# A change to a kernel

A Trainium2 kernel in Tile. Each change is traced through the code before it is run; then its result is given, and at the end why.

## The inputs

From the reference program:

~~~python
D_MODEL = 1024
BATCH = 1
SEQ = 256
DEPTH = 2
GRID_W = 64
CTX_LEN = 256
EPS = 1e-6
ROPE_BASE = 10000.0
ATTN_BLOCK = 128
A_HEADS = 4
A_DK = 128
A_DV = 128
A_WIDTH = A_HEADS * A_DK
HGRN_CHUNK = 16
B_HEADS = 4
B_HALF = 64
B_DV = 2 * B_HALF
B_WIDTH = B_HEADS * B_DV
EVEN_IN = 5 * A_WIDTH + 3 * B_WIDTH
C_HEADS = 16
C_KV_HEADS = 4
C_HEAD_DIM = 64
C_WINDOW = 128
ODD_IN = (C_HEADS + 2 * C_KV_HEADS) * C_HEAD_DIM
N_EXPERTS = 16
N_GROUPS = 4
EXPERTS_PER_GROUP = N_EXPERTS // N_GROUPS
TOP_K = 2
D_EXPERT = 1024
MOE_BLOCK = 128
N_EVEN = (DEPTH + 1) // 2
N_ODD = DEPTH // 2
F32 = jnp.float32
DEPTH_2 = 1
D_MIX = D_MODEL
ATTN_HEADS = 4
QK_NOPE_DIM = 128
QK_ROPE_DIM = 64
QK_HEAD_DIM = QK_NOPE_DIM + QK_ROPE_DIM
V_HEAD_DIM = 128
ATTN_WIDTH = ATTN_HEADS * V_HEAD_DIM
Q_LORA_RANK = 256
KV_LORA_RANK = 128
ROPE_THETA = 10000.0
Q_BLOCK = 128
LRU_WIDTH = D_MIX - ATTN_WIDTH
LRU_HEADS = 4
LRU_BLOCK = LRU_WIDTH // LRU_HEADS
CONV_WIDTH = 4
LRU_C = 8.0
D_FF_EXPERT = 256
def setup_inputs(seed=0):
    out = dict(first_inputs(seed))
    for name, value in second_inputs(seed + 1).items():
        if name != "x":
            out[name + "_2"] = value
    return out
def setup_inputs(seed=0):
    import zlib
    import numpy as np
    out = dict(_drawn_inputs(seed))
    spreads = {}
    factors = {'norm_mix_g': 2.769,
     'hgrn_lb_logits': 8.0,
     'hgrn_onorm_g': 4.229,
     'diff_subln_g': 3.317,
     'swa_sink': 64.0,
     'norm1_g_2': 3.122,
     'q_a_norm_2': 7.214,
     'kv_a_norm_2': 3.458,
     'q_norm_2': 8.0,
     'k_norm_2': 8.0,
     'lru_ba_2': 27.114,
     'lru_bx_2': 8.0,
     'attn_out_norm_2': 14.962,
     'lru_out_norm_2': 15.319,
     'b_router_group_2': 18.319,
     'b_router_expert_2': 27.913,
     'conv_b_2': 2.985,
     'norm2_g_2': 5.454}
    for name, (base, spread) in spreads.items():
        noise = np.random.default_rng([zlib.crc32(name.encode()), seed]).standard_normal(out[name].shape)
        drawn = base * np.exp(spread * noise) if base else spread * noise
        out[name] = __import__('jax').numpy.asarray(drawn.astype(out[name].dtype))
    for name, factor in factors.items():
        out[name] = (out[name] * factor).astype(out[name].dtype)
    return out
~~~

## The kernel

This version passes the check below. Parts that the changes do not touch are left out, as marked.

~~~python
import itertools
from contextlib import ExitStack
import numpy as np
import concourse.bass as bass
from concourse import mybir
from concourse.ap import AP
F32 = mybir.dt.float32
F32R = mybir.dt.float32r
BF16 = mybir.dt.bfloat16
I32 = mybir.dt.int32
U8 = mybir.dt.uint8
AF = mybir.ActivationFunctionType
# ... lines 13 to 16 left out
P = 128
D = 1024
KT = 8
# ... lines 20 to 29 left out
V_AB = 160
NVEC = 119, 176
NVR = 3
C_ID, C_TRI, C_SEL, C_GW, C_EW, C_TOK, C_E0 = 0, 128, 256, 258, 262, 294, 296
C_RK, C_LOW4, C_LOW8, C_ROW = 328, 344, 360, 424
NCST = 440
# ... lines 36 to 38 left out
PLAN = (96, 64, 96, 32) + (96, 64, 96, 64) + (96, 96, 64, 96) + (96, 64, 96, 64)
# ... lines 40 to 45 left out
def _consts():
# ... lines 47 to 58 left out
    half = 32
    inv = (1.0 / (np.float32(10000.0) ** (np.arange(0, half, 2, dtype=np.float32) / np.float32(half)))).astype(np.float32)
    ar = (t // 64).astype(np.float32)[:, None] * inv
    ac = (t % 64).astype(np.float32)[:, None] * inv
    ang = np.concatenate([ar, ar, ac, ac], -1).astype(np.float32)
    cs = np.cos(ang.astype(np.float64)).astype(np.float32).T
    sn = np.sin(ang.astype(np.float64)).astype(np.float32).T
# ... lines 66 to 84 left out
    for rank, i in enumerate(place):
        c[:, C_RK + i] = rank
        c[:, C_ROW + rank] = sum(PLAN[:i]) - sum(PLAN) % -P
    for col, n in ((C_LOW4, 4), (C_LOW8, 8)):
        c[:, col:col + n * n] = np.tri(n, n, -1).reshape(-1)
# ... lines 90 to 94 left out
    e[:, D_HM:D_HM + 1024] = m.reshape(P, 1024)
# ... lines 96 to 118 left out
        p, k, c = i
        h = KT // 2
        if isinstance(k, slice):
            return self.t[k.start // h][p, k.start % h:k.start % h + k.stop - k.start, c]
        return self.t[k // h][p, k % h, c]
class K:
    caps = (PLAN, 64, PLAN2)
    def __init__(self, tc, ins, out):
# ... lines 127 to 133 stand in the diff
    def t(self, pool, shape, tag, dt=F32, **kw):
        self.n += 1
        return pool.tile(list(shape), dt, name=f"{tag}_{self.n}", tag=tag, **kw)
    def pool(self, st, **kw):
        return st.enter_context(self.tc.tile_pool(**kw))
    def w2(self, pool, shape, dt=F32):
        return self.t(self.B or pool, shape, "w2", dt, bufs=self.nw2)
    def w4(self, pool, shape, dt=F32):
        return self.t(pool, shape, "w4", dt, bufs=self.nw4)
# ... lines 143 to 151 left out
    def setup(self, ctx, pages):
        tc, nc, I = self.tc, self.nc, self.I
        self.const = self.pool(ctx, name="const", bufs=1)
        self.pg = self.pool(ctx, name="pg", bufs=pages)
        self.npg = pages
        self.sm = self.pool(ctx, name="sm", bufs=4)
        cst = self.cst = self.const.tile([P, NCST], F32, name="cst")
        nc.sync.dma_start(out=cst, in_=I["cst"])
        self.idn = cst[:, C_ID:C_ID + P]
        self.late = self.pool(ctx, name="late", bufs=1, reuse_waits="tile")
        self.xs = Tokens([self.const.tile([P, 2, D], F32, name="xs"), self.t(self.late, [P, 2, D], "pg")])
        self.ones_b = self.const.tile([P, P], BF16, name="ones_b")
        nc.vector.memset(self.ones_b, 1.0)
        self.tri_b = self.const.tile([P, P], BF16, name="tri_b")
        nc.vector.tensor_copy(self.tri_b, cst[:, C_TRI:C_TRI + P])
        self.wn = 0
        self.nh = self.const.tile([P, 8], F32, name="nh")
        nc.vector.memset(self.nh, -0.5)
    def vectors(self, ps, vr):
        nc = self.nc
        nc.scalar.dma_start(out=vr, in_=self.I["vecs"].rearrange("(a p) n -> p a n", a=NVR))
        tp = self.t(ps, [P, NVR, P], "tp")
        for i in range(NVR):
            nc.tensor.transpose(tp[:, i, :], vr[:, i, :], self.idn)
        self.vc = self.const.tile([P, NVR * P], F32, name="vc")
        nc.vector.tensor_copy(self.vc, tp.rearrange("p a n -> p (a n)"))
        sg = self.t(self.sm, [P, 24], "sg", bufs=1)
        nc.scalar.activation(out=sg, in_=self.vc[:, 0:24], func=AF.Sigmoid)
        self.st = self.const.tile([P, 2, KT, 32], F32, name="st")
        nc.vector.memset(self.st, 0.0)
        for i, (s, j) in enumerate(((0, 0), (0, 1), (1, 0))):
            nc.vector.tensor_tensor(out=self.st[:, s, :, j], in0=self.vc[:, i * 8:(i + 1) * 8],
                                    in1=sg[:, i * 8:(i + 1) * 8], op=ALU.mult)
    def ada_chunk(self, ps, which, j, parts):
        nc, I = self.nc, self.I
        w = I["ada_w"][which] if which < 2 else I["w_ada_2"]
        s = 0 if which < 2 else 1
        wt = self.page(w[j])
        pa = self.t(ps, [P, 512], "ad", bufs=1) if which == 2 and j >= 4 else self.t(ps, [P, 512], "mm")
        for kk in range(2):
            for g in range(4):
# ... lines 193 to 199 stand in the diff
        self.rope = self.t(A, [P, 640], "rope", bufs=1)
        self.nc.sync.dma_start(out=self.rope, in_=self.I["cst2"][:, D_ROPE:D_ROPE + 640])
    def ada(self, ps, parts, which, vecs):
        nc = self.nc
        if which not in self.ac:
            self.ac[which] = self.const.tile([P, 6, KT, 2], F32, name=f"ac{which}")
        for v in vecs:
            for half in (range(2) if isinstance(v, int) else (v[1],)):
                v = v if isinstance(v, int) else v[0]
                pt = self.ada_chunk(ps, which, 2 * v + half, parts)
                pc = self.t(ps, [P, 4, P], "tp")
                for b in range(4):
                    nc.tensor.transpose(pc[:, b, :], pt[:, b * P:(b + 1) * P], self.idn)
                s = self.t(self.sm, [P, 4, 2], "ads")
                nc.vector.reduce_sum(out=s, in_=apx(pc, 0, [[P, 4], [1, 2], [32, 4]]), axis=AX.X)
# ... lines 215 to 220 stand in the diff
                                            in1=gcol.unsqueeze(2).to_broadcast([P, KT, 2]))
    def as_row(self, ps, tag, which, v, who, row):
        nc = self.nc
        for half in range(2):
            pr = self.t(ps, [P, 512], tag)
            for b in range(4):
                c = self.ac[which][:, v, half * 4 + b, who:who + 1]
                nc.tensor.matmul(out=pr[:, b * P:(b + 1) * P], lhsT=c.to_broadcast([P, P]), rhs=self.idn, start=True, stop=True)
            nc.scalar.copy(out=row[:, half * 512:(half + 1) * 512], in_=pr)
        return row
    def rstd(self, src, n, pool):
# ... lines 232 to 234 left out
        nc.scalar.activation(out=junk, in_=src, func=AF.Square, accum_out=ss)
# ... lines 236 to 243 left out
    def h_transposed(self, ps, pool, hT, tiles, acol, bcol, src=None):
        nc = self.nc
        for g0 in range(0, len(tiles), 2):
            who = tiles[g0][1]
            xn = []
            for ti, _ in tiles[g0:g0 + 2]:
                xi = self.xs[:, ti, :] if src is None else src[ti]
                r = self.rstd(xi, D, pool)
                x = self.w4(pool, [P, D])
                nc.vector.tensor_scalar(out=x, in0=xi, scalar1=r, scalar2=None, op0=ALU.mult)
                xn.append(x)
            self.transposed(ps, pool, hT, g0, who, xn, acol, bcol)
    def transposed(self, ps, pool, hT, g0, who, xn, acol, bcol):
        nc = self.nc
        for k2 in range(0, KT, 2):
            tp = self.t(ps, [P, 2, 2, P], "tp")
            for kk in range(2):
                for j in range(2):
                    nc.tensor.transpose(tp[:, kk, j, :], xn[j][:, (k2 + kk) * P:(k2 + kk + 1) * P], self.idn)
            f = self.w2(pool, [P, 2, 256])
            for kk in range(2):
                k = k2 + kk
                i = tp[:, kk].rearrange("p j t -> p (j t)")
                if kk:
                    nc.vector.tensor_scalar(out=f[:, kk, :], in0=i, scalar1=acol[:, k, who:who + 1],
                                            scalar2=bcol[:, k, who:who + 1], op0=ALU.mult, op1=ALU.add)
                else:
                    nc.scalar.activation(out=f[:, kk, :], in_=i, func=AF.Identity, scale=acol[:, k, who:who + 1],
                                         bias=bcol[:, k, who:who + 1])
            o = [x[:, k2:k2 + 2, g0 * P:(g0 + 2) * P] for x in hT]
            nc.scalar.copy(out=o[0], in_=f)
            nc.vector.tensor_tensor(out=o[1], in0=f, in1=o[0].bitcast(F32), op=ALU.subtract)
    def split(self, pool, w, tag, bufs, copy=None):
        nc = self.nc
        tags = [tag] * 2 if isinstance(tag, str) else tag
        bufs = [bufs] * 2 if isinstance(bufs, int) else bufs
        hi, lo = [], []
        for x, g, n in zip(w.t, tags, bufs):
# ... lines 282 to 284 left out
            for k in range(0, x.shape[1], m):
                (copy or nc.scalar.copy)(out=t[:, k:k + m], in_=x[:, k:k + m])
# ... lines 287 to 290 left out
    def proj_tok(self, ps, hT, t, w, c0, n):
        pm = self.t(ps, [P, n], "mm")
        ops = [(k, i, j) for k in range(KT) for i, j in ((0, 0), (0, 1), (1, 0))]
        for m, (k, i, j) in enumerate(ops):
# ... lines 295 to 297 left out
    def proj_feat(self, ps, hT, w, c0, t0, nt):
        pm = self.t(ps, [P, nt], "mm")
        ops = [(k, i, j) for k in range(KT) for i, j in ((0, 0), (0, 1), (1, 0))]
        for m, (k, i, j) in enumerate(ops):
# ... lines 302 to 304 left out
    def lower_bounds(self):
        nc, sm = self.nc, self.sm
        l = [self.vc[:, V_LB + 8 * i:V_LB + 8 * i + 8] for i in range(3)]
# ... lines 308 to 318 left out
        self.lb = self.const.tile([P, 8], F32, name="lb")
        self.olb = self.const.tile([P, 8], F32, name="olb")
        nc.vector.tensor_tensor(out=self.lb, in0=e[:, 0, :], in1=s, op=ALU.mult)
        nc.vector.tensor_scalar(out=self.olb, in0=self.lb, scalar1=-1.0, scalar2=1.0, op0=ALU.mult, op1=ALU.add)
    def head_norm(self, ps, A, o, gate, col, yT, slot):
        nc = self.nc
        sq = self.w2(A, [P, 4, P])
# ... lines 326 to 329 left out
        y = self.w2(A, [P, 4, P])
        nc.vector.tensor_tensor(out=y, in0=o, in1=r.unsqueeze(2).to_broadcast([P, 4, P]), op=ALU.mult)
        tp = self.t(ps, [P, 4, P], "tp")
        for n in range(4):
            nc.tensor.transpose(tp[:, n, :], y[:, n, :], self.idn)
        o = yT[:, slot, :]
        if gate is None:
            nc.scalar.activation(out=o, in_=tp.rearrange("p n t -> p (n t)"), func=AF.Copy, scale=col)
# ... lines 338 to 340 left out
    def hgrn_head(self, ps, A, hT, w, h, vt, yT):
        nc = self.nc
        pq = self.proj_feat(ps, hT, w, 0, 0, 512)
        sq = self.w2(A, [P, 512])
        nc.scalar.activation(out=sq, in_=pq, func=AF.Sigmoid)
        q = self.w2(A, [P, 512])
        nc.vector.scalar_tensor_tensor(out=q, in0=pq, scalar=float(P) ** -0.5, in1=sq, op0=ALU.mult, op1=ALU.mult)
        T = self.w4(A, [P, 2, 512])
        K2 = self.w4(A, [P, 2, 512])
        for d in range(2):
            pf = self.proj_feat(ps, hT, w, (1 + d) * P, 0, 512)
            sf = self.w2(A, [P, 512])
            nc.scalar.activation(out=sf, in_=pf, func=AF.Sigmoid)
            c = d * 4 + h
            nc.vector.tensor_scalar(out=T[:, 1 - d, :], in0=sf, scalar1=self.olb[:, c:c + 1], scalar2=self.lb[:, c:c + 1],
                                    op0=ALU.mult, op1=ALU.add)
            nc.scalar.activation(out=K2[:, d, :], in_=T[:, 1 - d, :], func=AF.Copy, scale=-1.0, bias=1.0)
        ks = self.w2(A, [P, 512])
        self.tt(ks, K2[:, 0, :], K2[:, 1, :], ALU.add)
        Q2 = self.w4(A, [P, 2, 512])
        nc.vector.tensor_tensor(out=Q2, in0=T, in1=q.unsqueeze(1).to_broadcast([P, 2, 512]), op=ALU.mult)
        yield
        pd = self.t(ps, [P, 4, P], "lv")
        for n in range(4):
            nc.tensor.matmul(out=pd[:, n, :], lhsT=ks[:, n * P:(n + 1) * P], rhs=q[:, n * P:(n + 1) * P], start=True, stop=True)
        Pm = self.w2(A, [P, 4, P])
        nc.scalar.copy(out=Pm, in_=pd)
        Tb = self.w4(A, [P, 1024])
        for l in range(7):
            b, nl = 1 << l, 512 >> l
            kc = self.w2(A, [P, 512])
            nc.scalar.copy(out=kc, in_=apx(K2, 0, [[2 * b, 256 >> l], [512 + b, 2], [1, b]]))
            pl = self.t(ps, [P, 4, P], "lv")
# ... lines 374 to 376 left out
            nc.vector.copy_predicated(out=Pm, mask=self.hm[:, l, :].unsqueeze(1).to_broadcast([P, 4, P]), data=pl)
            qv = apx(Q2, 0, [[512 + b, 2], [2 * b, nl // 2], [1, b]])
            nc.vector.tensor_tensor(out=qv, in0=qv, in1=apx(T, 1, [[nl - 1, 2], [2, nl // 2], [0, b]]), op=ALU.mult)
            for d in range(2):
                kv = apx(K2, d * (512 + b), [[2 * b, nl // 2], [1, b]])
                nc.vector.tensor_tensor(out=kv, in0=kv, in1=apx(T, (1 - d) * (nl + 1), [[2, nl // 2], [0, b]]), op=ALU.mult)
            Tn = Tb[:, 1024 - 2 * nl:1024 - nl].rearrange("p (d n) -> p d n", d=2)
            nc.vector.tensor_tensor(out=Tn, in0=apx(T, 0, [[nl, 2], [2, nl // 2]]), in1=apx(T, 1, [[nl, 2], [2, nl // 2]]), op=ALU.mult)
            T = Tn
# ... lines 386 to 419 left out
        self.head_norm(ps, A, po, sg, self.vc[:, V_ON:V_ON + 1], yT, h)
        yield
    def rope_t(self, ps, A, src, out):
        nc = self.nc
        pr = self.t(ps, [P, 256], "lv")
        nc.tensor.matmul(out=pr, lhsT=self.rope[:, 0:P], rhs=src, start=True, stop=True)
        a = self.w2(A, [P, 256])
        nc.vector.tensor_tensor(out=a, in0=pr, in1=self.rope[:, 384:640], op=ALU.mult)
        nc.vector.tensor_tensor(out=out, in0=src, in1=self.rope[:, 128:384], op=ALU.mult)
        nc.vector.tensor_tensor(out=out, in0=out, in1=a, op=ALU.add)
    def diff_lambda(self):
        nc, sm = self.nc, self.sm
        dl = self.t(sm, [P, 2, 2, 64], "dl", bufs=1)
        nc.sync.dma_start(out=dl.rearrange("p a b c -> p (a b c)"), in_=self.I["diff_lambda"].rearrange("o a b -> o (a b)").broadcast_to([P, 256]))
        pr = self.t(sm, [P, 2, 64], "dlp", bufs=1)
        nc.vector.tensor_tensor(out=pr, in0=dl[:, :, 0, :], in1=dl[:, :, 1, :], op=ALU.mult)
        s = self.t(sm, [P, 2], "dls", bufs=1)
        nc.vector.reduce_sum(out=s, in_=pr, axis=AX.X)
        nc.scalar.activation(out=s, in_=s, func=AF.Exp)
        self.lam = self.const.tile([P, 1], F32, name="lam")
        nc.vector.tensor_tensor(out=self.lam, in0=s[:, 0:1], in1=s[:, 1:2], op=ALU.subtract)
        nc.vector.tensor_scalar(out=self.lam, in0=self.lam, scalar1=0.2, scalar2=None, op0=ALU.add)
        self.subg = self.const.tile([P, 1], F32, name="subg")
        nc.vector.tensor_scalar(out=self.subg, in0=self.vc[:, V_SUB:V_SUB + 1], scalar1=0.8, scalar2=None, op0=ALU.mult)
    def diff_head(self, ps, A, hT, w, c0, h, vt, yT):
        nc = self.nc
        qk = []
        for i in range(2):
            pm = self.proj_feat(ps, hT, w, c0 + i * P, 0, 512)
            raw = self.w2(A, [P, 256])
            nc.scalar.copy(out=raw, in_=pm[:, 0:256])
            t = self.w2(A, [P, 512])
            nc.scalar.copy(out=t[:, 256:512], in_=pm[:, 256:512])
# ... lines 453 to 457 left out
        for ti in range(4):
            k0, nk = (0, 512) if ti < 2 else (256, 256)
            nt = nk // P
            pr, rc = [], []
            for m in range(2):
                sc = self.t(ps, [P, nk], "lv")
# ... lines 464 to 468 left out
                p_ = self.w2(A, [P, nk])
                s_ = self.t(self.sm, [P, 1], "s")
                nc.scalar.activation(out=p_, in_=sc, func=AF.Exp, scale=0.125, bias=mx, accum_out=s_)
                r_ = self.t(self.sm, [P, 1], "r")
                nc.vector.reciprocal(out=r_, in_=s_)
                pr.append(p_)
                rc.append(r_)
            nc.vector.tensor_tensor(out=rc[1], in0=rc[1], in1=self.lam, op=ALU.mult)
            nc.scalar.activation(out=pr[1], in_=pr[1], func=AF.Copy, scale=rc[1])
            nc.vector.scalar_tensor_tensor(out=pr[0], in0=pr[0], scalar=rc[0], in1=pr[1], op0=ALU.mult, op1=ALU.subtract)
            tp = self.t(ps, [P, nt, P], "tp")
            for j in range(nt):
                nc.tensor.transpose(tp[:, j, :], pr[0][:, j * P:(j + 1) * P], self.idn)
            aT = self.w2(A, [P, nt, P])
            nc.scalar.copy(out=aT, in_=tp)
# ... lines 484 to 487 left out
        self.head_norm(ps, A, po, None, self.subg, yT, 4 + h)
        yield
    def out_proj(self, ps, A, yT, w, tiles, rows, layer, tmp=None, x0=None):
        nc = self.nc
        for ti in tiles:
            for half in range(2):
                pm = self.proj_tok(ps, yT, ti, w[half], 0, 512)
                g = rows[ti // 2][:, half * 512:(half + 1) * 512]
                t = tmp() if tmp else self.w2(A, [P, 512])
                nc.vector.tensor_tensor(out=t, in0=pm, in1=g, op=ALU.mult)
                x = self.xs[:, ti, half * 512:(half + 1) * 512]
                o = x if x0 is None else x0[ti][:, half * 512:(half + 1) * 512]
                (nc.vector if half else nc.gpsimd).tensor_tensor(out=x, in0=o, in1=t, op=ALU.add)
            self.router(ps, A, layer, ti)
    def begin_B(self, name):
        self.stB = ExitStack()
        self.B = self.pool(self.stB, name=name, bufs=2, side="right", reuse_waits="tile")
        return self.B
    def end_B(self, st, n, name, h=True):
        self.stB.close()
        self.B = None
        self.stB = ExitStack()
        if h:
            H = self.pool(self.stB, name=f"H{name}", bufs=1, side="right", reuse_waits="tile")
            self.h = tuple(self.t(H, [P, 2, D], f"h{i}", F32R) for i in range(2))
        self.ahead = [self.pool(self.stB, name=f"pg{name}", bufs=n, side="right", reuse_waits="tile")] * n
        return self.pool(st, name=f"Y{name}", bufs=1, side="right", reuse_waits="tile")
    def split_y(self, A, yT, tags):
        hi, lo = (self.t(A, list(yT.shape), tag, F32R, bufs=1) for tag in tags)
        for k in range(0, KT, 2):
            self.nc.scalar.copy(out=hi[:, k:k + 2, :], in_=yT[:, k:k + 2, :])
            self.nc.vector.tensor_tensor(out=lo[:, k:k + 2, :], in0=yT[:, k:k + 2, :], in1=hi[:, k:k + 2, :].bitcast(F32),
                                         op=ALU.subtract)
        return hi, lo
    def router_start(self, ps, A, layer):
        nc, I = self.nc, self.I
# ... lines 524 to 532 left out
        if layer < 2:
            nc.sync.dma_start(out=self.lb, in_=I["router_b"].unsqueeze(0).broadcast_to([P, nl]))
# ... lines 535 to 541 left out
        a = self.ac[layer]
        pb = self.t(ps, [P, nw, nl], "lv")
# ... lines 544 to 552 left out
        else:
            self.tt(self.rb, pb, self.lb.unsqueeze(1), ALU.add)
    def router(self, ps, A, layer, t):
# ... lines 556 to 558 left out
        junk = self.w4(A, [P, D])
        ss = self.t(self.sm, [P, 1], "ss")
        nc.scalar.activation(out=junk, in_=x, func=AF.Square, accum_out=ss)
        nc.vector.tensor_scalar(out=ss, in0=ss, scalar1=1.0 / D, scalar2=EPS, op0=ALU.mult, op1=ALU.add)
        r = self.t(self.sm, [P, 1], f"rr{t}", bufs=1)
        nc.gpsimd.tensor_tensor(out=r, in0=ss, in1=self.nh[:, 0:1], op=ALU.pow)
        if self.h:
            hi, lo = (y[:, t, :] for y in self.h)
            nc.scalar.activation(out=hi, in_=x, func=AF.Copy, scale=r)
            nc.vector.scalar_tensor_tensor(out=lo, in0=x, scalar=r, in1=hi.bitcast(F32), op0=ALU.mult, op1=ALU.subtract)
        self.rr.append(r)
        for k4 in range(2):
            tp = self.t(ps, [P, 4, P], "tp")
            for kk in range(4):
                k = k4 * 4 + kk
                nc.tensor.transpose(tp[:, kk, :], x[:, k * P:(k + 1) * P], self.idn)
            (nc.vector.tensor_copy if k4 else nc.scalar.copy)(out=xT[:, k4 * 4:k4 * 4 + 4, :], in_=tp)
        nl = self.rb.shape[2]
        pl = self.t(ps, [P, nl], "lv")
        for k in range(KT):
            nc.tensor.matmul(out=pl, lhsT=xT[:, k, :], rhs=self.rwa[w][:, k, :], start=(k == 0), stop=(k == KT - 1))
        nc.vector.scalar_tensor_tensor(out=self.L[:, t, :], in0=pl, scalar=r, in1=self.rb[:, w, :], op0=ALU.mult, op1=ALU.add)
    def mixer0(self):
# ... lines 582 to 588 stand in the diff
            for i in range(4):
# ... lines 590 to 596 stand in the diff
            hT = tuple(self.t(A, [P, KT, 512], f"hT{i}", F32R, bufs=1) for i in range(2))
            self.h_transposed(ps, A, hT, [(0, 0), (1, 0), (2, 1), (3, 1)], acol, bcol, x0)
            def weights(src):
                return self.split(A, self.page(src), "wh", 3)
            vt, dv = (self.t(A, [P, 4, 512], n, bufs=1) for n in ("vt", "dv"))
            w = weights(I["w0a"][0])
            self.hm = self.t(A, [P, 8, P], "hm", U8, bufs=1)
            hm = self.w4(A, [P, 1024])
            nc.sync.dma_start(out=hm, in_=I["cst2"][:, D_HM:D_HM + 1024])
            nc.vector.tensor_copy(self.hm.rearrange("p l t -> p (l t)"), hm)
            self.rope_tables(A)
# ... lines 608 to 613 stand in the diff
                w = weights(I["w0a"][1])
                for t in range(4):
                    nc.scalar.copy(out=dv[:, t, :], in_=self.proj_tok(ps, hT, t, w, 0, 512))
            def H(h):
                if h not in hg:
                    hg[h] = self.hgrn_head(ps, A, hT, weights(I["w0b"][h]), h, vt, yT)
                next(hg[h])
            def F(h):
                if h not in df:
# ... lines 623 to 631 stand in the diff
            self.router_start(ps, A, 0)
            g1 = [self.as_row(ps, "lv", 0, 2, who, self.w4(A, [P, D])) for who in range(2)]
            x0 = []
            for i in range(4):
                x = self.w4(A, [P, D])
                nc.scalar.dma_start(out=x, in_=I["x" if i < 2 else "ctx"][0, (i % 2) * P:(i % 2 + 1) * P, :])
                x0.append(x)
            wo = []
            for half in range(2):
                w = self.page(I["even_w_out"][half])
                wo.append(self.split(A, w, ("wh", "vt" if half else "wh"), (3, 1 if half else 3)))
            self.out_proj(ps, A, self.split_y(A, yT, ("hT0", "hT1")), wo, range(4), g1, 0, x0=x0)
# ... lines 644 to 652 stand in the diff
            self.gain(1, 1, self.vc[:, V_NM1:V_NM1 + 8])
            self.rope_tables(B)
            swa = self.t(B, [P, 256], "swa", bufs=1)
            nc.sync.dma_start(out=swa, in_=I["cst2"][:, D_SWA + P:D_SWA + 384])
            sink = self.t(A, [P, 16], "sink", bufs=1)
            nc.sync.dma_start(out=sink, in_=I["swa_sink"].broadcast_to([P, 16]))
            nsink = self.t(A, [P, 16], "nsink", bufs=1)
            self.ts(nsink, sink, -1.0, ALU.mult)
            hT = tuple(self.t(B, [P, KT, 512], f"hT{i}", F32R, bufs=1) for i in range(2))
            self.h_transposed(ps, A, hT, [(0, 0), (1, 0), (2, 1), (3, 1)], self.ac[1][:, 1], self.ac[1][:, 0])
            kT = []
            w = self.split(A, w, "wh", 4)
            for b in range(2):
                pm = self.proj_feat(ps, hT, w, b * P, 0, 512)
                raw = self.w2(A, [P, 256])
                nc.scalar.copy(out=raw, in_=pm[:, 0:256])
                t = self.t(B, [P, 512], "kT")
                nc.scalar.copy(out=t[:, 256:512], in_=pm[:, 256:512])
                self.rope_t(ps, A, raw, t[:, 0:256])
                kT.append(t)
            v = self.t(B, [P, 4, 256], "v", bufs=1)
# ... lines 674 to 680 stand in the diff
                pm = self.proj_feat(ps, hT, w, (b % 4) * P, 0, 256)
                raw = self.w2(A, [P, 256])
                nc.scalar.copy(out=raw, in_=pm)
# ... lines 684 to 694 stand in the diff
            g1 = [self.as_row(ps, "lv", 1, 2, 0, self.w4(A, [P, D]))]
            wo = []
# ... lines 697 to 703 stand in the diff
        nb = self.t(self.sm, [P, 2, 2], "nb4")
        sm = self.t(self.sm, [P, 2, 2], "sm4")
        pr = []
        for m in range(2):
            h = heads[m]
            for t in range(2):
                sc = self.t(ps, [P, 512], "lv")
# ... lines 711 to 716 left out
                p_ = self.w2(A, [P, 512])
                nc.scalar.activation(out=p_, in_=sc, func=AF.Exp, scale=0.125, bias=nb[:, m, t:t + 1], accum_out=sm[:, m, t:t + 1])
                pr.append(p_)
# ... lines 720 to 725 left out
        for m in range(2):
            kh = (b // 4) * 2 + m
            pT = self.w4(A, [P, 4, 256])
            for t in range(2):
                x = pr[2 * m + t]
                if t:
                    self.ts(x, x, sm[:, m, t:t + 1], ALU.mult)
                else:
                    nc.scalar.activation(out=x, in_=x, func=AF.Copy, scale=sm[:, m, t:t + 1])
                tp = self.t(ps, [P, 4, P], "tp")
                for j in range(4):
                    nc.tensor.transpose(tp[:, j, :], x[:, j * P:(j + 1) * P], self.idn)
                (nc.vector.tensor_copy if t else nc.scalar.copy)(out=pT[:, :, t * P:(t + 1) * P], in_=tp)
# ... lines 739 to 741 left out
        nc.vector.tensor_copy(yT[:, b, :], po)
    def early2(self, tmp):
        nc, I, A = self.nc, self.I, self.sm
# ... lines 745 to 749 left out
        nc.sync.dma_start(out=inv, in_=I["cst2"][:, D_INV:D_INV + 32])
        ang, k = (tmp[:, i:i + 64].rearrange("p (t n) -> p t n", t=2) for i in (32, 96))
        self.tt(ang, inv.unsqueeze(1).to_broadcast([P, 2, 32]), pf.unsqueeze(2).to_broadcast([P, 2, 32]), ALU.mult)
        magic = 12582912.0
        def parts_of(m):
            c, rest = [], m
            for _ in range(2):
# ... lines 757 to 770 left out
        for i, (shift, add) in enumerate(((0.25, np.pi / 2), (0.0, 0.0))):
# ... lines 772 to 779 left out
        lam = self.vc[:, V_LAM:V_LAM + 4]
# ... lines 781 to 792 left out
        self.ts(self.hb2, self.vc[:, V_BA:V_BA + 8], 0.5, ALU.mult)
    def rope_tok(self, A, x, c, s, out):
        n = x.shape[1]
        cb, sb = (a.unsqueeze(1).to_broadcast([P, n, 32]) for a in (c, s))
# ... lines 797 to 803 left out
    def mixer2(self):
        tc, nc, I = self.tc, self.nc, self.I
        self.nw2, self.nw4 = 5, 3
        with ExitStack() as st:
            A = self.pool(st, name="A2", bufs=2, reuse_waits="tile")
            ps = self.pool(st, name="psA2", bufs=2, space=PSUM, reuse_waits="tile")
            B = self.begin_B("B2")
            row = self.t(self.pg, [P, D], "pg")
# ... lines 812 to 814 left out
            wkvb = self.t(B, [P, D], "wkvb", bufs=1)
            nc.sync.dma_start(out=row, in_=I["final_norm_g"].unsqueeze(0).broadcast_to([P, D]))
# ... lines 817 to 819 left out
            nc.sync.dma_start(out=caus, in_=I["cst2"][:, D_CAUS:D_CAUS + P])
            nc.sync.dma_start(out=qn, in_=I["q_norm_2"][:, P:192].broadcast_to([P, 64]))
            nc.sync.dma_start(out=kn, in_=I["k_norm_2"][:, P:192].broadcast_to([P, 64]))
            posb = self.t(B, [P, 256], "posb", I32, bufs=1)
            nc.sync.dma_start(out=posb, in_=I["positions_2"].broadcast_to([P, 256]))
            wg = self.t(B, [P, 2, 4, P], "wg", bufs=1)
            nc.sync.dma_start(out=wg[:, 0], in_=I["lru_wa_2"][0].rearrange("h i j -> i h j"))
            nc.sync.dma_start(out=wg[:, 1], in_=I["lru_wx_2"][0].rearrange("h i j -> i h j"))
            self.gain(2, 1, self.vc[:, V_N1:V_N1 + 8])
            hT = tuple(self.t(A, [P, KT, 256], f"hT{i}", F32R, bufs=1) for i in range(2))
            xg = self.t(A, [P, 2, D], "mT", bufs=1)
            junk = self.t(A, [P, 2, D], "qkT", bufs=1)
            xn, rs = [], []
            for t in range(2):
# ... lines 834 to 837 left out
                for i, src in enumerate((x, g)):
                    nc.scalar.activation(out=junk[:, t, :], in_=src, func=AF.Square, accum_out=ss[:, i:i + 1])
                ms = self.t(self.sm, [P, 2], "ms2f", bufs=2)
                self.ts(ms, ss, 1.0 / D, ALU.mult)
# ... lines 842 to 845 left out
                n = self.w4(A, [P, D])
# ... lines 847 to 849 left out
            self.transposed(ps, A, hT, 0, 0, xn, self.ac[2][:, 1], self.ac[2][:, 0])
            for t in range(2):
                nc.scalar.activation(out=self.xs[:, t, :], in_=xg[:, t, :], func=AF.Copy, scale=rs[t][:, 0:1])
            mT = self.t(A, [P, KT, 256], "mT", bufs=1)
            lat = self.t(B, [P, 2, 448], "lat", bufs=1)
            w0 = self.split(A, w0, "wh", 2)
            for t in range(2):
                nc.scalar.copy(out=lat[:, t, :], in_=self.proj_tok(ps, hT, t, w0, 0, 448))
            gl = self.lru_gate(ps, A, B, hT)
            ada = [lambda v=v, i=i: self.ada(ps, A, 2, ((v, i),)) for v in (2, 4, 3, 5) for i in range(2)]
            lru = self.lru(ps, A, B, hT, gl, wg, posb, mT)
            wos = []
            def wo():
                half = len(wos)
                w = self.page(I["w_out_2"][half])
                wos.append(self.split(A, w, ("hT0", "hT1") if half else ("wh", "wh"), 1 if half else 2))
            todo = iter(ada[0:3] + [lru, None, None, *ada[3:4], lru, None, *ada[4:5], lru, *ada[5:], wo, wo])
# ... lines 867 to 872 left out
            Y = self.end_B(st, PA2, "2", h=False)
            self.ffn_gain(2)
            self.router_start(ps, A, 2)
            g1 = [self.as_row(ps, "lv", 2, 2, 0, self.w4(A, [P, D]))]
            self.out_proj(ps, A, self.split_y(A, mT, ("qkT", "aux")), wos, range(2), g1, 2, lambda: self.t(Y, [P, 512], "t", bufs=2))
    def mla(self, ps, A, B, lat, wqb, wkvb, qn, kn, caus, mT, fill):
# ... lines 879 to 958 left out
        for t in range(2):
# ... lines 960 to 965 left out
            for h0 in range(2):
# ... lines 967 to 979 left out
                for i in range(nh):
                    nc.scalar.activation(out=p_[:, i, :], in_=sc[:, i, :], func=AF.Exp, scale=scale, bias=mx[:, i:i + 1],
                                         accum_out=s_[:, h0 + 2 * i:h0 + 2 * i + 1])
# ... lines 983 to 1012 left out
    def lru(self, ps, A, B, hT, gl, wg, posb, mT):
# ... lines 1014 to 1080 left out
        pr = self.t(ps, [P, 2, P], "lv")
# ... lines 1082 to 1088 left out
    def tt(self, out, a, b, op):
        self.nc.vector.tensor_tensor(out=out, in0=a, in1=b, op=op)
# ... lines 1091 to 1127 left out
    def route_sigmoid(self, R, L, nt, normed):
# ... lines 1129 to 1135 left out
        pr = self.t(R, [P, nt * 4, 6], "prs")
# ... lines 1137 to 1142 left out
        goh, _ = self.first_max(R, gs, self.cst[:, C_GW:C_GW + 4], "goh")
        rk = self.ranks(R, sg, 4)
        oh = self.chosen(R, rk, goh, E, 4)
        def weights():
            wt = self.t(R, [P, 2, nt], "wt")
# ... lines 1148 to 1156 left out
    def route_softmax(self, R, L, nt, normed):
# ... lines 1158 to 1164 left out
        def weights():
# ... lines 1166 to 1179 left out
            wt = self.t(R, [P, 2, nt], "wt")
# ... lines 1181 to 1187 left out
    def slots(self, ps, R, oh, nt, E, plan):
# ... lines 1189 to 1191 left out
        pr = self.t(ps, [P, nt + 1, E], "x")
# ... lines 1193 to 1249 left out
    def pick(self, R, oh, g, tag):
        _, _, nt, E = oh.shape
# ... lines 1252 to 1270 left out
    def beyond(self, R, oh, info, nt, E, plan, ob):
        nc = self.nc
        rank, base, cap, _ = info
# ... lines 1274 to 1300 left out
        nc, nt, ps = self.nc, s.nt, s.ps
# ... lines 1302 to 1337 left out
    def block(self, s, base):
# ... lines 1339 to 1350 left out
        for j in range(2):
            a = self.t(M, [P, n], "sa", bufs=1)
            nc.vector.scalar_tensor_tensor(out=a, in0=s.rows[j], scalar=sid, in1=s.rows[2 + j], op0=ALU.is_equal, op1=ALU.mult,
                                           accum_out=w[:, j:j + 1])
# ... lines 1355 to 1376 left out
    def scatter(self, s, blocks, n=P, last=False):
        nc = self.nc
        parts = []
# ... lines 1380 to 1394 left out
    def expert_wide(self, s, src, x64, x32, s0):
        nc, ps, M = self.nc, s.ps, s.M
# ... lines 1397 to 1399 left out
        for k2 in range(0, KT, 2):
            if s.base is None:
# ... lines 1402 to 1404 left out
                rows = [[w[:, kk, :] for w in ws] for kk in range(2)]
# ... lines 1406 to 1440 left out
        py = self.t(ps, [P, 512], "py", bufs=1) if x64 else None
# ... lines 1442 to 1464 left out
        nc, ps, M = self.nc, s.ps, s.M
# ... lines 1466 to 1493 left out
        py = [self.t(ps, [P, 512], f"py{h}", bufs=1) for h in range(2)]
# ... lines 1495 to 1509 left out
    def moe(self, layer, plan, npages):
        tc, nc, I = self.tc, self.nc, self.I
# ... lines 1512 to 1516 left out
        with ExitStack() as st:
            M = self.pool(st, name=f"M{layer}", bufs=2, reuse_waits="tile")
            G = self.pool(st, name=f"G{layer}", bufs=1, reuse_waits="tile")
            P2 = self.pool(st, name=f"P{layer}", bufs=npages, reuse_waits="tile") if npages else None
            ps = self.pool(st, name=f"psM{layer}", bufs=2, space=PSUM, reuse_waits="tile")
            self.own = self.ahead + [P2] * npages
            self.pools = self.ahead + [self.late] * (layer > 0) + [self.pg] * self.npg + [P2] * npages
            if self.ahead:
                st.enter_context(self.stB)
                self.ahead = []
            s = type("S", (), {})()
            s.M, s.ps, s.nt, s.layer, s.blk, s.base, s.nw4 = M, ps, nt, layer, {}, None, (6, 3, 3)[layer]
# ... lines 1529 to 1540 left out
            e0 = self.cst[:, C_E0:C_E0 + 32]
# ... lines 1542 to 1544 left out
            nc.vector.scalar_tensor_tensor(out=self.iota.rearrange("p (a b) -> p a b", b=32), scalar=32.0, op0=ALU.mult, op1=ALU.add,
                                           in0=e0[:, 0:nx // 32].unsqueeze(2).to_broadcast([P, nx // 32, 32]),
                                           in1=e0.unsqueeze(1).to_broadcast([P, nx // 32, 32]))
            L = self.L
            def normed():
                s.h, self.h = self.h, None
                missing = () if s.h else range(nt)
                s.h = s.h or tuple(self.t(M, [P, nt, D], f"h{i}", F32R, bufs=1) for i in range(2))
                for t in missing:
                    x = self.t(M, [P, D], "w4", bufs=s.nw4)
                    nc.scalar.activation(out=x, in_=self.xs[:, t, :], func=AF.Copy, scale=self.rr[t])
                    nc.scalar.copy(out=s.h[0][:, t, :], in_=x)
# ... lines 1557 to 1559 left out
            s.g2 = [self.as_row(ps, "x", layer, 5, w, self.t(M, [P, D], "w4", bufs=s.nw4)) for w in range(nw)]
            s.ei = self.places(s, G, info[3], E) if info[3] is not None else None
            s.rows = self.slot_rows(s, (sl[:, 0, :], sl[:, 1, :]), ("tp", "py0") if layer == 2 else None)
            if nt == 4:
# ... lines 1564 to 1566 left out
                self.tt(s.ds, self.ac[0][:, 3, :, 1], self.ac[0][:, 3, :, 0], ALU.subtract)
# ... lines 1568 to 1581 left out
            def need(k):
                while s.got < k:
                    next(s.todo[0])
            def ready():
                if len(s.rows) > 2:
                    return
                wt = weights()
                s.rows += self.slot_rows(s, (wt[:, 0, :], wt[:, 1, :]))
# ... lines 1590 to 1592 left out
            s.todo = [None, None]
            def work():
                for g in s.todo:
                    if g:
                        next(g, None)
            def finish(i):
                if s.todo[i]:
                    for _ in s.todo[i]:
                        pass
                s.todo[i] = None
            s.work, s.need, s.got = work, need, 0
            def scatter_to(n, last=False):
                nonlocal done
                b = range(done // P, -(-n // P) if last else n // P)
                if b:
                    finish(1)
                    s.todo[1] = self.scatter(s, b, n - b[-1] * P if last else P, last)
                    done = (b[-1] + 1) * P
            s.todo[0] = itertools.chain(*[fill(x) for x in spans[:2]])
            for i, r in enumerate(rounds):
                if i:
                    finish(0)
                    if i + 1 < len(rounds):
                        s.todo[0] = fill(spans[i + 1])
                for p, ne in r:
# ... lines 1618 to 1626 left out
                    while len(late) > (layer == 2 and p + ne < E):
                        g, e = late.pop(0)
                        for _ in g:
# ... lines 1630 to 1636 left out
    def slot_rows(self, s, cols, tags=None):
        out = []
        for i, src in enumerate(cols):
            pr = self.t(s.ps, [P, s.nt, P], tags[i], bufs=1) if tags else self.t(s.ps, [P, s.nt, P], "x")
            for t in range(s.nt):
                self.nc.tensor.matmul(out=pr[:, t, :], lhsT=src[:, t:t + 1].to_broadcast([P, P]), rhs=self.idn, start=True, stop=True)
            r = self.t(s.M, [P, s.nt * P], f"row{self.nrow % 4}", bufs=1)
            self.nrow += 1
            self.nc.scalar.copy(out=r, in_=pr.rearrange("p t n -> p (t n)"))
# ... lines 1646 to 1651 left out
    def overflow(self, s, G, slo, end, nbl, E, ob, srcs, xtile):
# ... lines 1653 to 1658 left out
        with tc.If(n > 0):
            s.rows = self.slot_rows(s, (slo[:, 0, :], slo[:, 1, :])) + s.rows[2:]
            with tc.For_i(0, n, 1) as i:
# ... lines 1662 to 1672 left out
                for _ in self.gather(s, G, slo, s.base, ob, xT):
# ... lines 1674 to 1676 left out
                if s.layer < 2:
                    self.expert_wide(s, src, (xT, 0), None, 0)
                else:
                    for _ in self.expert_narrow(s, [src], xT, 0, 0):
                        pass
                for _ in self.scatter(s, [0], ob):
                    pass
                self.ts(it, it, 1.0, ALU.add)
# ... lines 1685 to 1697 stand in the diff
    a = {n: np.ascontiguousarray(v) for n, v in inputs.items()}
    d = dict(a)
    vec = [a["c"], a["c_ctx"], a["c_2"], a["norm_mix_g"][0], a["norm_mix_g"][1], a["norm1_g_2"], a["hgrn_lb_logits"],
           a["hgrn_onorm_g"], a["diff_subln_g"], a["q_a_norm_2"], a["kv_a_norm_2"], a["conv_w_2"], a["conv_b_2"],
           a["lru_ba_2"], a["lru_bx_2"], a["lru_lambda_2"], a["attn_out_norm_2"], a["lru_out_norm_2"],
           a["q_norm_2"][0, :P], a["k_norm_2"][0, :P]]
    v = np.concatenate([np.reshape(i, -1) for i in vec])
    vr = np.zeros((NVR * P, P), np.float32)
    vr[:NVEC[0]] = v.reshape(NVEC[0], P)
    v = [a["norm_ffn_g"][0], a["norm_ffn_g"][1], a["norm2_g_2"], a["final_norm_g"], a["ada_b"], a["b_ada_2"]]
    vr[P:P + NVEC[1]] = np.concatenate([np.reshape(i, -1) for i in v]).reshape(NVEC[1], P)
    d["vecs"] = vr
    d["cst"], d["cst2"] = _consts()
    w = a["even_w_in"][0].reshape(KT, P, 8, 512)
    def pg(x):
        return np.ascontiguousarray(x.transpose(1, 0, 2))
    q, ff, fb, i, g, dq, dk, dv = (w[:, :, j] for j in range(8))
    def cols(x, n):
        x = x.reshape(*x.shape[:-2], KT, P, x.shape[-1] // n, n)
        return np.ascontiguousarray(np.moveaxis(x, (-2, -3, -4), (-4, -3, -2)))
    def pairs(x):
# ... lines 1719 to 1724 stand in the diff
    d["moe2_gu"] = np.stack([a[n][0].reshape(32, KT, P, 256).transpose(0, 2, 1, 3) for n in ("w_gate_2", "w_up_2")], 1)
    d["moe2_d"] = np.ascontiguousarray(a["w_down_2"][0].reshape(32, 2, P, D).transpose(0, 2, 1, 3))
    d["w0a"] = np.stack([pg(i), pg(dv)])
    d["w0b"] = np.stack([pg(np.concatenate([x[:, :, h * P:(h + 1) * P] for x in (q, ff, fb, g)], -1)) for h in range(4)])
    d["w0c"] = np.stack([pg(np.concatenate([x[:, :, h * P:(h + 1) * P] for x in (dq, dk)], -1)) for h in range(4)])
    perm = np.concatenate([np.arange(64) + 64 * (8 * g + i + 4 * m) for g in range(2) for i in range(4) for m in range(2)])
    w = a["odd_w_qkv"][0]
    w = np.concatenate([w[:, :D][:, perm], w[:, D:]], 1).reshape(KT, P, 3, 512)
    d["w1"] = np.ascontiguousarray(w.transpose(2, 1, 0, 3))
    d["w1o"] = cols(a["odd_w_out"][0][perm], 512)
    w = a["w_in_2"][0].reshape(KT, P, 1472)
# ... lines 1736 to 1742 stand in the diff
        "b_router_expert_2", "moe2_gu", "moe2_d"]
def kernel(**inputs):
    import concourse.bacc as _bacc
    import concourse.tile as _tile
    from concourse.bass_utils import run_bass_kernel_spmd as _run
    arrays = prepare({n: np.asarray(v) for n, v in inputs.items()})
    nc = _bacc.Bacc("TRN2", target_bir_lowering=False, num_devices=1)
    ins = {n: nc.dram_tensor(f"in_{n}_dram", a.shape, mybir.dt.from_np(a.dtype), kind="ExternalInput").ap()
           for n, a in arrays.items()}
    out = nc.dram_tensor("out_0_dram", (1, 256, D), F32, kind="ExternalOutput").ap()
# ... lines 1753 to 1756 left out
~~~

## The check

Each version is built for the chip and then run in the instruction-level simulator with its race detector on. The run must end, and the outputs must be finite and agree with the reference within bounds. A version can fail by a data race, a semaphore race, a deadlock, NaN or inf, wrong values, a read of memory that it has not written, or a refusal by the build. The simulator fills memory that was never written with NaN and refuses most reads of bytes that still belong to an earlier tile. Tile gives a tile its slot at its first write; tiles of one tag take their slots in the order in which the code first writes them, while other ready work may be reordered; a deadlock over slots is found when the kernel is built. The race detector takes semaphore waits and drains, with what follows from them, as order. Queue order serves between TensorE's matmuls and transposes, except in the row-tile case below; on another engine it does not order a compute instruction's write after an earlier compute instruction's read, whatever the distance. It also counts as data races, when nothing orders them, two engines on one PSUM bank and 32-partition quadrant, reads included; two matmuls from different row tiles of one tiling mode into one bank and quadrant; and two Pool instructions in which different Q7 cores both read or both write the same 16 partitions, the cores being counted from each operand's start partition. A wait on an engine's compute instruction covers its earlier compute instructions. Most reads of SBUF or PSUM bytes last written under another tensor's name are refused, padding included.

## Change 1, to the kernel above

~~~diff
--- before.py
+++ after.py
@@ -127,7 +127,7 @@
         self.tc, self.nc, self.I, self.out = tc, tc.nc, ins, out
         self.n = 0
         self.ac = {}
-        self.nw2, self.nw4 = 10, 7
+        self.nw2, self.nw4 = 8, 6
         self.B = self.h = None
         self.ahead = []
         self.nrow = 0
@@ -193,7 +193,7 @@
                 k = g + 4 * kk
                 nc.tensor.matmul(out=pa[32 * g:32 * g + 32, :], lhsT=self.st[:, s, k, :],
                                  rhs=wt[:, k, :], start=(kk == 0), stop=(kk == 1))
-        pt = self.w2(parts, [P, 512]) if which == 2 and j >= 4 else self.t(parts, [P, 512], "part")
+        pt = self.w2(parts, [P, 512])
         (nc.scalar.copy if j % 2 else nc.vector.tensor_copy)(out=pt, in_=pa)
         return pt
     def rope_tables(self, A):
@@ -215,6 +215,35 @@
                 c = V_AB + which * 48 + v * 8 + half * 4
                 nc.vector.tensor_tensor(out=self.ac[which][:, v, half * 4:half * 4 + 4, :], in0=s,
                                         in1=self.vc[:, c:c + 4].unsqueeze(2).to_broadcast([P, 4, 2]), op=ALU.add)
+    def c_rows(self, ps, pool, who):
+        nc = self.nc
+        rows = self.t(pool, [P, 2, D], "crow", bufs=1)
+        for i, (s, j) in enumerate(who):
+            for half in range(2):
+                pr = self.t(ps, [P, 512], "lv")
+                for b in range(4):
+                    c = self.st[:, s, half * 4 + b, j:j + 1]
+                    nc.tensor.matmul(out=pr[:, b * P:(b + 1) * P], lhsT=c.to_broadcast([P, P]), rhs=self.idn, start=True, stop=True)
+                nc.scalar.copy(out=rows[:, i, half * 512:(half + 1) * 512], in_=pr)
+        return rows
+    def ada_rows(self, pool, rows, which, vecs):
+        nc = self.nc
+        if which not in self.ac:
+            self.ac[which] = self.const.tile([P, 6, KT, 2], F32, name=f"ac{which}")
+        n = 2 if which < 2 else 1
+        w = self.I["ada_wt"][which] if which < 2 else self.I["ada_wt2"]
+        for v in vecs:
+            acc = self.t(pool, [P, KT, 2], "acc")
+            for b in range(KT):
+                wt = self.t(pool, [P, D], "adw", bufs=3)
+                nc.gpsimd.dma_start(out=wt, in_=w[v * KT + b])
+                for j in range(n):
+                    o = wt if j == n - 1 else self.t(pool, [P, D], "adw", bufs=3)
+                    nc.gpsimd.tensor_tensor(out=o, in0=wt, in1=rows[:, j], op=ALU.mult)
+                    nc.scalar.activation(out=o, in_=o, func=AF.Copy, accum_out=acc[:, b, j:j + 1])
+            c = V_AB + which * 48 + v * 8
+            o = self.ac[which][:, v, :, 0:n]
+            self.tt(o, acc[:, :, 0:n], self.vc[:, c:c + 8].unsqueeze(2).to_broadcast([P, KT, n]), ALU.add)
     def gain(self, which, v, gcol):
         a = self.ac[which][:, v]
         self.nc.vector.scalar_tensor_tensor(out=a, in0=a, scalar=1.0, op0=ALU.add, op1=ALU.mult,
@@ -582,7 +611,7 @@
         tc, nc, I = self.tc, self.nc, self.I
         with ExitStack() as st:
             A = self.pool(st, name="A", bufs=2, reuse_waits="tile")
-            parts = self.pool(st, name="parts", bufs=3, reuse_waits="tile")
+            parts = self.pool(st, name="parts", bufs=2, reuse_waits="tile")
             ps = self.pool(st, name="psA", bufs=2, space=PSUM, reuse_waits="tile")
             self.vectors(ps, self.w2(A, [P, NVR, P]))
             x0 = []
@@ -590,7 +619,7 @@
                 x = self.w4(A, [P, D])
                 nc.scalar.dma_start(out=x, in_=I["x" if i < 2 else "ctx"][0, (i % 2) * P:(i % 2 + 1) * P, :])
                 x0.append(x)
-            self.ada(ps, parts, 0, (1, 0))
+            self.ada(ps, A, 0, (1, 0))
             self.gain(0, 1, self.vc[:, V_NM0:V_NM0 + 8])
             acol, bcol = self.ac[0][:, 1], self.ac[0][:, 0]
             self.lower_bounds()
@@ -608,6 +637,7 @@
             self.diff_lambda()
             for t in range(4):
                 nc.scalar.copy(out=vt[:, t, :], in_=self.proj_tok(ps, hT, t, w, 0, 512))
+            rows = self.c_rows(ps, parts, ((0, 0), (0, 1)))
             yT = Columns(self.xs)
             hg, df = {}, {}
             def dval(_=0):
@@ -623,9 +653,9 @@
                     df[h] = self.diff_head(ps, A, hT, weights(I["w0c"][h]), 0, h, dv, yT)
                 next(df[h])
             def a0(v):
-                self.ada(ps, parts, 0, (v,))
+                self.ada_rows(parts, rows, 0, (v,))
             def a1(v):
-                self.ada(ps, parts, 1, (v,))
+                self.ada_rows(parts, rows, 1, (v,))
             for f, v in ((H, 0), (H, 0), (H, 0), (H, 0), (a0, 2), (dval, 0), (F, 0), (F, 0), (H, 1), (F, 0), (H, 1), (H, 1), (H, 1), (a0, 4), (F, 1), (F, 1), (H, 2), (F, 1), (a1, 1), (H, 2), (H, 2), (H, 2), (a0, 3), (F, 2), (F, 2), (H, 3), (F, 2), (H, 3), (H, 3), (H, 3), (a0, 5), (F, 3), (F, 3), (a1, 0), (F, 3), (a1, 2)):
                 f(v)
             self.ffn_gain(0)
@@ -644,9 +674,9 @@
     def mixer1(self):
         tc, nc, I = self.tc, self.nc, self.I
         with ExitStack() as st:
-            self.nw4 = 5
+            self.nw2, self.nw4 = 6, 5
             A = self.pool(st, name="A1", bufs=2, reuse_waits="tile")
-            parts = self.pool(st, name="parts1", bufs=3, reuse_waits="tile")
+            parts = self.pool(st, name="parts1", bufs=2, reuse_waits="tile")
             ps = self.pool(st, name="psA1", bufs=2, space=PSUM, reuse_waits="tile")
             B = self.begin_B("B1")
             w = self.page(I["w1"][2])
@@ -674,7 +704,8 @@
             for t in range(4):
                 nc.scalar.copy(out=v[:, t, :], in_=self.proj_tok(ps, hT, t, w, 256, 256))
             yT = self.t(A, [P, KT, 256], "yT1", bufs=1)
-            todo = [(w_, (v_, h_)) for w_, v_ in ((1, 4), (1, 3), (1, 5), (2, 1), (2, 0)) for h_ in range(2)]
+            rows = self.c_rows(ps, B, ((0, 0), (0, 1)))
+            todo = [(1, 4), None, (1, 3), None, (1, 5), None, (2, 1), (2, 0)]
             for b in range(8):
                 if b % 4 == 0:
                     w = self.split(A, self.page(I["w1"][b // 4]), "wh", 4)
@@ -684,11 +715,10 @@
                 q = self.w2(A, [P, 256])
                 self.rope_t(ps, A, raw, q)
                 self.swa_block(ps, A, q, kT[b // 4], v, b, sink, nsink, swa, yT)
-                for _ in range((1, 1, 1, 1, 1, 1, 1, 1)[b]):
-                    w_, v_ = todo.pop(0)
-                    self.ada(ps, parts, w_, (v_,))
-            for w_, v_ in todo:
-                self.ada(ps, parts, w_, (v_,))
+                if todo[b]:
+                    if b == 6:
+                        rows = self.c_rows(ps, B, ((1, 0),))
+                    self.ada_rows(B, rows, todo[b][0], todo[b][1:])
             Y = self.end_B(st, PA1, "1")
             self.ffn_gain(1)
             self.router_start(ps, A, 1)
@@ -697,7 +727,7 @@
             for half in range(2):
                 w = self.page(I["w1o"][half])
                 wo.append(self.split(A, w, "wh", 4))
-            self.out_proj(ps, A, self.split_y(Y, yT, ("y0", "y1")), wo, range(2), g1, 1, lambda: self.t(parts, [P, 512], "part"))
+            self.out_proj(ps, A, self.split_y(Y, yT, ("y0", "y1")), wo, range(2), g1, 1, lambda: self.t(parts, [P, 512], "part", bufs=1))
     def swa_block(self, ps, A, q, k, v, b, sink, nsink, swa, yT):
         nc = self.nc
         heads = [(b // 4) * 8 + (b % 4) + 4 * m for m in range(2)]
@@ -1685,13 +1715,13 @@
 def body(tc, ins, out):
     with ExitStack() as ctx:
         k = K(tc, ins, out)
-        k.setup(ctx, 6)
+        k.setup(ctx, 5)
         k.mixer0()
-        k.moe(0, k.caps[0], 2)
+        k.moe(0, k.caps[0], 3)
         k.mixer1()
-        k.moe(1, k.caps[1], 4)
+        k.moe(1, k.caps[1], 5)
         k.mixer2()
-        k.moe(2, k.caps[2], 0)
+        k.moe(2, k.caps[2], 1)
         for t in range(2):
             tc.nc.sync.dma_start(out=out.rearrange("o (t p) d -> p (o t) d", p=P)[:, t, :], in_=k.xs[:, t, :])
 def prepare(inputs):
@@ -1719,6 +1749,8 @@
         x = x.reshape(*x.shape[:-2], x.shape[-2] // (2 * P), 2, P, x.shape[-1])
         return np.moveaxis(x, -2, -3)
     d["ada_w"], d["w_ada_2"] = cols(a["ada_w"], 512), cols(a["w_ada_2"][0], 512)
+    d["ada_wt"] = np.ascontiguousarray(a["ada_w"].transpose(0, 2, 1)).reshape(2, 48, P, D)
+    d["ada_wt2"] = np.ascontiguousarray(a["w_ada_2"][0].T).reshape(48, P, D)
     d["even_w_out"], d["w_out_2"] = cols(a["even_w_out"][0], 512), cols(a["w_out_2"][0], 512)
     d["moe_gu"] = np.stack([pairs(a["moe_w_gate"]), pairs(a["moe_w_up"])], 3)
     d["moe_d"] = np.ascontiguousarray(pairs(a["moe_w_down"]))
@@ -1736,7 +1768,7 @@
     d["w2a"] = pg(w[:, :, :448])
     d["w2b"] = np.ascontiguousarray(w[:, :, 448:].reshape(KT, P, 2, 512).transpose(2, 1, 0, 3))
     return {n: d[n] for n in _INS}
-_INS = ["x", "ctx", "vecs", "cst", "cst2", "w0a", "w0b", "w0c", "ada_w", "even_w_out", "diff_lambda",
+_INS = ["x", "ctx", "vecs", "cst", "cst2", "w0a", "w0b", "w0c", "ada_w", "ada_wt", "ada_wt2", "even_w_out", "diff_lambda",
         "router_w", "router_b", "moe_gu", "moe_d",
         "final_norm_g", "swa_sink", "w1", "w1o", "w_ada_2", "positions_2", "w2a", "w2b", "q_norm_2", "k_norm_2", "w_q_b_2",
         "w_kv_b_2", "lru_wa_2", "lru_wx_2", "w_out_2", "w_router_group_2", "b_router_group_2", "w_router_expert_2",
~~~

### Trace

1. The hunks in order.
- `__init__`: `nw2` 10→8, `nw4` 7→6.
- `ada_chunk`: `pt` always comes from `w2`; the `part` tag goes.
- New `c_rows` (tag `crow`, [P,2,D], PSUM tag `lv`) and `ada_rows` (tags `adw` bufs 3, `acc`; SWDGE loads, Pool multiply, ScalarE sum), writing `ac[which]`.
- mixer0: `parts` bufs 2; the first `ada` uses `A`; `rows` is made; `a0`/`a1` use `ada_rows`.
- mixer1: `nw2` 6; `rows`, `todo` and `ada_rows` on `B`; `part` bufs 1.
- `body`: pages 6→5, MoE pages 2/4/0→3/5/1.
- `prepare`/`_INS`: `ada_wt`, `ada_wt2`.

2. Space. `crow` is 2·1024·4 = 8 KiB, `adw` 3·4 = 12 KiB, `acc` small. In mixer0 the `part` tag gives back 6 KiB, `w2` two slots of 2 KiB and `w4` one of 4 KiB. A page [P,8,512] is 16 KiB, and one of those goes as well. That is about 20 KiB added against 30 returned. In mixer1 the same 20 KiB stands against 4 (`part`), 8 (`w2`) and 16 (page). The MoE phases trade one `pg` page for one `P2` page. No growth appears.

3. Slots with six `w4`. In mixer0 `x0` holds four, and `h_transposed` takes two `xn`. Any junk tile in `rstd` lies in left-out lines. If it is a `w4`, it dies after its Square, so a slot returns. Near the end `g1` takes two and the second `x0` four, six in all. `router` then writes `junk = self.w4(A, [P, D])` as the seventh; this comes after `out_proj` has read `x0[0]` for both halves, so that slot is free. Later tiles free one `x0` each. No cycle is visible there.

4. Slots with fewer `w2`. In mixer1 `swa_block` holds `q` and four `p_`, five of six; `raw` ends with `rope_t`. Lines 711–716 and 720–725 are left out. In mixer0 the interleaved heads hold `q`, `ks` or `Pm` and the two `qk` tiles over yields, plus two `p_` and short temporaries, which fits eight on the printed lines. Left-out lines cannot be counted.

5. `c_rows` arithmetic. `c = self.st[:, s, half*4+b, j:j+1]`, broadcast to [P,P], times `idn` gives out[m,n] = Σp c[p]·idn[p,n] = c[n] on every row. `half*512 + b*128 + n` is thus element k·128+p of the silu vector, as `st` was built from `vc`. Each `pr` is 512 fp32, one bank. For `who` = ((0,0),(0,1)), both halves of `rows` are filled.

6. `ada_rows` arithmetic. `ada_wt` is the transpose, 48 blocks of 128 outputs by 1024 inputs; block `v*KT+b` holds outputs of vector v, chunk b. The first trip (b=0, j=0) writes a fresh `adw` tile with `wt·rows[:,0]`. ScalarE then sums it into `acc[:,0,0:1]`. At j=1 `o = wt`, so the product is in place and its sum goes to `acc[:,0,1:2]`. The middle trip b=4 and the last b=7 do the same on their columns. The bias at `V_AB + which*48 + v*8` has eight columns in the same order as the old halves. The values match the old ones.

7. Engine legality and order. The Pool multiply has only SBUF operands, as the Trainium skill's page on the GPSIMD engine requires. All Pool operands start at partition 0, so core k keeps its own 16 partitions. At j=1 Pool overwrites `wt` after Pool's own j=0 read. Is that write after read ordered? It is a dependency between tracked tile accesses, and the framework gives it the wait. The next DMA into a slot waits on release of the tile. Three `adw` slots hold `wt`, `o` and one prefetch, and a trip needs two, so it advances.

8. Second `c_rows` in mixer1. `crow` has bufs=1, and at b=6 the new tile waits for the last Pool reads of the old one, which were issued at b=4. `who` has one entry, so only `rows[:,0]` is written. With which=2, n=1, only `rows[:, 0]` is read. That closes this read.

9. `ac[2]` columns. The tile is [P,6,KT,2]. The removed `ada` route added `s`, [P,4,2], and so wrote both last-axis columns; column 1 came from the zeroed part of `st`. The new line is `o = self.ac[which][:, v, :, 0:n]` with n=1. At b=6 it writes `ac[2][:,1,:,0]`, at b=7 `ac[2][:,0,:,0]`. Who writes `ac[2][:,1,:,1]`? mixer2's `ada` calls cover v in (2, 4, 3, 5) only, through `ada` with both columns. Nothing printed writes column 1 of v=1 before it is read.

10. Who reads it? mixer2 calls `self.gain(2, 1, self.vc[:, V_N1:V_N1 + 8])`. There `a = self.ac[which][:, v]` is [P,KT,2], used whole as `in0=a`, with `in1` broadcast to [P, KT, 2]. Eight fp32 per partition at column 1 are read without ever having been written. `ac2` is a one-slot tile of the `const` pool, created at its first write in `ada_rows`; no memset touches it. The read sits on every schedule.

11. Consequence of that read. The result in column 1 is (NaN+1)·g. Afterwards `transposed(..., 0, 0, xn, ...)` uses `who:who+1` with who=0 and `as_row` uses who 0, so column 1 does not reach the output by the printed lines. The final numbers would stay finite, yet the read itself is one of never-written memory, which the check counts as a failure.

12. Remaining places. `a1` covers v=1, 0, 2 and mixer1 covers 4, 3, 5 for layer 1, all with n=2. Layer 0 gets 1, 0 by `ada` and 2, 4, 3, 5 by `ada_rows`. `_INS` names both new arrays. Nothing further turns up.

13. Weighing. Slot pressure in left-out lines is only possible, while the unwritten column read by `gain(2, 1, ...)` is certain. NaN on the way is its by-product; the cause met first is the read of unwritten bytes. The forecast is a failure by such a read.

Verdict before the run: it reads memory that it has not written, or goes out of bounds (chance of passing: 7 in 100).

### Result

The version read memory that it had not written, or went out of bounds.

~~~text
RuntimeError: Attempt to read data for sbuf tensor ac2_9516 (id: 1427) accessed memory that's partially uninitialized
~~~

## Trying a fix

Steps 9 and 10 found this fault. `ac2_9516` is `self.ac[2]`, "partially uninitialized" because `ada_rows` with n=1 writes only column 0 of v=1, and `self.gain(2, 1, ...)` reads both. A repair must write both columns where the vector is made, as the removed `ada` route did.

~~~diff
--- before.py
+++ after.py
@@ -243,6 +243,6 @@
                     nc.scalar.activation(out=o, in_=o, func=AF.Copy, accum_out=acc[:, b, j:j + 1])
             c = V_AB + which * 48 + v * 8
-            o = self.ac[which][:, v, :, 0:n]
-            self.tt(o, acc[:, :, 0:n], self.vc[:, c:c + 8].unsqueeze(2).to_broadcast([P, KT, n]), ALU.add)
+            a = acc if n == 2 else acc[:, :, 0:1].to_broadcast([P, KT, 2])
+            self.tt(self.ac[which][:, v], a, self.vc[:, c:c + 8].unsqueeze(2).to_broadcast([P, KT, 2]), ALU.add)
     def gain(self, which, v, gcol):
         a = self.ac[which][:, v]
~~~

With n=1 the one sum is spread over both columns, so v=1 and v=0 of `ac[2]` are whole before `gain` reads them; column 1 stays finite and the printed users take column 0. No tile, slot or byte is added, and n=2 is unchanged. What remains is a fault that the stop hid: a race reported late, or a routing choice moved by the other summation order of `ada_rows`. Both seem less likely than a pass. Chance of passing: 83 in 100.

The patched version passed the check.

The run confirms that writing v=1 whole closes the read, and that no fault hidden behind it shows in the simulator; the patched version was not run on a chip. The patch cures the fault and gives up only the bias-only value of column 1. The forecast's "the printed users take column 0" is false of `gain`, which takes both. A `memset` of `ac[2]` at its creation would also mend it, so the try's "must write both columns where the vector is made" is too strong.

## Why change 1 failed

The deciding rule, that most reads of memory not yet written are refused, is the check's, and it holds even for a column whose result nobody uses. Before the change the `ada` route protected these lines: it wrote both columns, column 1 from the zeroed part of `st` plus the bias.

A chip (not run) would compute a useless column from stale bytes, and the printed code shows no path from it to the output: only the checker objects.

The trace in hindsight. The trace's forecast was right. Step 9 decided it by asking who writes `ac[2][:,1,:,1]`, and step 10 found the reader. Step 2 miscounts the page slot. `split` walks `w.t`, the tiles of a page: a page is two tiles of [P, 4, 512], and one slot of `pg` returns 8 KiB, not 16. In `mixer0` that makes 6 + 4 + 4 + 8 = 22 KiB returned against 8 + 12 = 20 added, and in `mixer1` 4 + 8 + 8 = 20 against 20 plus the small `acc`; the margin is far thinner than step 2 says, though the build still fitted. Step 10's count of eight unwritten fp32 per partition holds. Step 11's statement that column 1 stays out of the output rests on printed lines. Steps 3 and 4 lean on left-out lines of `rstd`, the heads and `swa_block`; since the patched version keeps those slot counts and passed, the doubts over space and slots are settled for this build.

To carry over. When a new routine replaces one that filled a whole tile and writes only the columns it needs, look up every later reader of that tile and compare the slice it reads, used or not, with all that has been written to the tile by then.
